# A change to a kernel

A Trainium2 kernel in raw Bass. Each change is traced through the code before it is run; then its result is given, and at the end why.

## The inputs

From the reference program:

~~~python
D_MODEL = 1024
BATCH = 1
SEQ = 256
DEPTH = 1
HQ_A = 8
HKV_A = 2
DH_A = 64
WINDOW = 128
BLOCK_A = 128
H_B = 4
DK_B = 128
DV_B = 256
GK_RANK = 16
GATE_NORMALIZER = 16.0
CHUNK_B = 64
SUB_B = 16
D_FF = 2816
CONV_W = 3
EPS = 1e-6
QA_W = HQ_A * DH_A
KVA_W = HKV_A * DH_A
QKB_W = H_B * DK_B
VB_W = H_B * DV_B
SPLITS = (QA_W, KVA_W, KVA_W, QKB_W, QKB_W, VB_W, VB_W, GK_RANK, D_MODEL, D_MODEL)
IN_W = QA_W + 2 * KVA_W + 2 * QKB_W + 2 * VB_W + GK_RANK + 2 * D_MODEL
DEPTH_2 = 2
N_EVEN = (DEPTH_2 + 1) // 2
N_ODD = DEPTH_2 // 2
POOL_WINDOWS = (2, 4, 8, 16)
POOL_GROUPS = len(POOL_WINDOWS)
POOL_GROUP_DIM = D_MODEL // POOL_GROUPS
SSM_EXPAND = 2
SSM_D_INNER = SSM_EXPAND * D_MODEL
SSM_HEAD_DIM = 64
SSM_N_HEADS = SSM_D_INNER // SSM_HEAD_DIM
SSM_N_GROUPS = 8
SSM_HEADS_PER_GROUP = SSM_N_HEADS // SSM_N_GROUPS
SSM_D_STATE = 128
SSM_CONV = 4
SSM_CHUNK = 128
SSM_BC_DIM = SSM_N_GROUPS * SSM_D_STATE
SSM_CONV_DIM = SSM_D_INNER + 2 * SSM_BC_DIM
N_EXPERTS = 8
def setup_inputs(seed=0):
    out = dict(first_inputs(seed))
    for name, value in second_inputs(seed + 1).items():
        if name != "x":
            out[name + "_2"] = value
    return out
def setup_inputs(seed=0):
    import zlib
    import numpy as np
    out = dict(_drawn_inputs(seed))
    spreads = {}
    factors = {'q_norm_g': 2.897, 'k_norm_g': 3.176, 'sinks': 9.761, 'conv_b': 2.866}
    for name, (base, spread) in spreads.items():
        noise = np.random.default_rng([zlib.crc32(name.encode()), seed]).standard_normal(out[name].shape)
        drawn = base * np.exp(spread * noise) if base else spread * noise
        out[name] = jnp.asarray(drawn.astype(out[name].dtype))
    for name, factor in factors.items():
        out[name] = (out[name] * factor).astype(out[name].dtype)
    return out
~~~

## The kernel

This version passes the check below. Parts that the changes do not touch are left out, as marked.

~~~python
import concourse.bass as bass
from concourse import mybir
from contextlib import ExitStack
F32 = mybir.dt.float32
F32R = mybir.dt.float32r
BF16 = mybir.dt.bfloat16
I32 = mybir.dt.int32
ALU = mybir.AluOpType
ACT = mybir.ActivationFunctionType
AX = mybir.AxisListType
P = 128
S = 256
T = S // P
D = 1024
DC = D // P
EPS, SSM_EPS = 1e-6, 1e-5
QA, KVA, QKB, VB, GKR = 512, 128, 512, 1024, 16
DH, HKV, GQ = 64, 2, 4
HB, DKB, DVB = 4, 128, 256
# ... lines 20 to 34 left out
NE, FE = 8, 3584
MAX_TASKS = NE + (2 * S - NE) // P
UC = 2048
RAW, SPL = 6, 3
WB = 512
def schedule():
    first, at = {}, 0
    for name, n in (("in", 24), ("wa", 2), ("wb", 4), ("wo", 4), ("ffn0", 33), ("pool", 1), ("ffn1", 33),
                    ("dt", 1), ("xbc", 16), ("z", 8), ("sout", 8), ("moe", 0)):
        first[name] = at
        at += n
    return first
UNIT = schedule()
# ... lines 48 to 59 left out
def bcast(ap, axis, n):
    a = ap.unsqueeze(axis)
    shape = list(a.shape)
    shape[axis] = n
    return a.to_broadcast(shape)
def block_kernel(nc, I, out, stop="all"):
    ctx = ExitStack()
    with ctx:
        def sb(name, shape, dt=F32):
            return ctx.enter_context(nc.sbuf_tensor(name, shape, dt))
        def sem(name):
            return ctx.enter_context(nc.semaphore(name))
        def rows(w):
            return w.rearrange("(k p) n -> p k n", p=P)
# ... lines 74 to 84 left out
        x_v = I["x"][0].rearrange("(t p) d -> p t d", p=P)
# ... lines 86 to 92 left out
        a1_hi = nc.alloc_sbuf_tensor_at("a1_hi", [P, DC, S], F32R, offset=A1_AT)
        a1_lo = nc.alloc_sbuf_tensor_at("a1_lo", [P, DC, S], F32R, offset=A1_AT + 4 * DC * S)
# ... lines 95 to 97 left out
        vec = sb("vec", [P, 3 * P])
# ... lines 99 to 104 left out
        wr = sb("wr", [P, DC, NE])
        tasks = sb("tasks", [1, 16], I32)
        ident, upper, lower, ones = (cst[:, k * P:(k + 1) * P] for k in range(4))
        amask = cst[:, 4 * P:6 * P]
        iota_row, iota_col = cst[:, 6 * P:7 * P], cst[:, 7 * P:7 * P + 1]
        wgk = sm[0:GKR, 0:8, :].rearrange("p a b -> p (a b)")
        sinks, dt_bias, a_log, d_skip = rowv[:, 0:8], rowv[:, 8:40], rowv[:, 40:72], rowv[:, 72:104]
        ss, sd, rstd = stat[:, 0:2], stat[:, 2:4], stat[:, 4:6]
        def region(at, *dims):
            n = 1
            for d in dims:
                n *= d
            v = arena[:, at:at + n]
            if len(dims) == 2:
                v = v.rearrange("p (a b) -> p a b", a=dims[0])
            if len(dims) == 3:
                v = v.rearrange("p (a b c) -> p a b c", a=dims[0], b=dims[1])
            return v
        V_MIX, V_FFN, V_CB, V_CW, V_BGK, V_G2, V_QG, V_KG, VA_N = 0, 8, 16, 38, 104, 108, 110, 111, 112
        V_POOL, V_DENSE, V_SSD, V_MOE, V_GN, V_SCB = (P + n for n in (0, 8, 16, 24, 32, 48))
        VB_N = 80
        V_SCW = 2 * P
        TMP = 11808
# ... lines 128 to 140 stand in the diff
        tile_done = sem("tile_done")
        N_CONST = 10 + 4 * 7
        class Chain:
            def __init__(self, eng, name, rounds=0, per=0):
                self.eng, self.sem, self.n, self.base, self.per = eng, sem(name), 0, rounds, per
            def link(self, ins):
                self.n += 1
                ins.then_inc(self.sem, 1)
                self.eng.wait_ge(self.sem, self.base * self.per + self.n)
# ... lines 150 to 154 left out
        PHASES = ["mix", "ffn0", "pool", "ffn1", "ssd", "all"]
        level = PHASES.index(stop)
        UPD = {"mix": 4, "ffn0": 8, "pool": 12, "ffn1": 16, "ssd": 20}
        def used(u, rounds=0):
            return RAW * rounds + u + 1
        def load(sp, u, src, rounds=0, part=None):
            if u >= RAW:
                sp.wait_ge(lo_done, RAW * rounds + u - RAW + 1)
            k, n = src.shape[-2], src.shape[-1]
            dst = raw[:, u % RAW, 0:k * n].rearrange("p (k n) -> p k n", k=k) if part is None else part
            return sp.dma_start(dst, src).then_inc(raw_full[u % RAW], 16)
        LAST = [UNIT["ffn0"], UNIT["pool"], UNIT["ffn1"], UNIT["dt"], UNIT["moe"], UNIT["moe"] + 1000][level]
        def split_hi(act, u, rounds=0):
            if u >= LAST:
                return
            act.wait_ge(raw_full[u % RAW], 16 * rounds + 16 * (u // RAW + 1))
            if u >= SPL:
                act.wait_ge(unit_used, RAW * rounds + u - SPL + 1)
            for part in (slice(0, UC // 2), slice(UC // 2, UC)):
                nc.scalar.activation(w_hi[:, u % SPL, part], raw[:, u % RAW, part], ACT.Copy).then_inc(hi_done, 1)
        def split_lo(dve, u, rounds=0):
            if u >= LAST:
                return
            for n, part in enumerate((slice(0, UC // 2), slice(UC // 2, UC))):
                dve.wait_ge(hi_done, 2 * RAW * rounds + 2 * u + n + 1)
                last = nc.vector.tensor_tensor(w_lo[:, u % SPL, part], raw[:, u % RAW, part],
                                               w_hi[:, u % SPL, part].bitcast(F32), ALU.subtract)
            last.then_inc(lo_done, 1)
# ... lines 183 to 186 left out
        def mm_rows(pe, u, banks, rounds=0, n=WB, halves=(0, 1), turn=None, middle=None):
            for half in halves:
                pe.wait_ge(lo_done, RAW * rounds + u + half + 1)
                slot = (u + half) % SPL
                for k in range(4):
# ... lines 192 to 194 left out
                    for t in range(T):
                        cols = slice(k * n, (k + 1) * n)
                        last = mm3(banks[t][:, 0:n], a0_hi[:, kc, t * P:(t + 1) * P], a0_lo[:, kc, t * P:(t + 1) * P],
# ... lines 198 to 201 left out
        def mm_cols(pe, u, outs, rounds=0, n=WB, turn=None):
            for half in range(2):
                pe.wait_ge(lo_done, RAW * rounds + u + half + 1)
                slot = (u + half) % SPL
                for k in range(4):
                    kc = 4 * half + k
                    if turn:
                        pe.wait_ge(turn_lo, 2 * TURN[turn] + kc + 1)
                    for f in range(n // P):
                        cols = slice(k * n + f * P, k * n + (f + 1) * P)
# ... lines 212 to 222 stand in the diff
                        mm = mm3(banks[2 * t + half][:, :], lh, ll, w_hi[:, slot, cols], w_lo[:, slot, cols],
                                 first and k == 0, last_one and k == nk - 1)
            mm.then_inc(unit_used, 1)
        def mm_down_last(pe, u, src_hi, src_lo, banks, nk=2):
            pe.wait_ge(lo_done, u + 1)
            slot = u % SPL
            for t in range(T):
                for k in range(nk):
                    lh, ll = src_hi[:, k, t * P:(t + 1) * P], src_lo[:, k, t * P:(t + 1) * P]
                    for half in range(2):
                        cols = slice(k * D + half * 512, k * D + (half + 1) * 512)
                        mm = mm3(banks[2 * t + half][:, :], lh, ll, w_hi[:, slot, cols], w_lo[:, slot, cols],
                                 False, k == nk - 1)
                mm.then_inc(unit_used if t else tile_done, 1)
        def sqrt_table(act):
            nc.scalar.activation(stat[:, 6:7], ident[:, 0:1], ACT.Sqrt)
        NORMS = ["mix", "ffn0", "pool", "ffn1", "ssd", "moe", "final"]
# ... lines 240 to 249 stand in the diff
                nc.scalar.activation(sd[:, t:t + 1], ss[:, t:t + 1], ACT.Sqrt, scale=1.0 / D, bias=EPS).then_inc(sq_sum, 1)
        def norm_dve(dve, name, chain):
            n = NORMS.index(name)
# ... lines 253 to 257 left out
        TURN_BANK = {"mix": 2, "ffn0": 2, "ffn1": 2, "ssd": 2, "pooled": 0, "yb": 4, "y": 0, "moe": 0}
# ... lines 259 to 261 left out
        def turn_norm_pe(pe, name, done):
            for t in range(T):
                pe.wait_ge(h_ready, T * NORMS.index(name) + t + 1)
                for b in range(4):
                    for c in (b, b + 4):
                        last = nc.tensor.transpose(turn_at(name, c)[:, t * P:(t + 1) * P], h[:, t, c * P:(c + 1) * P], ident)
                    if t == T - 1:
                        last.then_inc(done, 1)
        def turn_gain_pe(pe, name, src, chunks):
# ... lines 271 to 279 left out
        def turn_act(act, name, dst_hi, chunks, bank=0):
            for b in range(chunks // 2):
                act.wait_ge(turned, TURN[name] + b + 1)
                nc.scalar.activation(dst_hi(2 * b, 2), ps[bank + b][:, :].rearrange("p (c s) -> p c s", c=2),
                                     ACT.Copy).then_inc(turn_hi, 2)
        def turn_gain_act(act, name, dst_hi, chunks, gain):
            for c in range(chunks):
# ... lines 287 to 291 left out
                nc.scalar.activation(dst_hi(c, 1), turn_at(name, c), ACT.Copy, scale=vec[:, g:g + 1]).then_inc(turn_hi, 1)
# ... lines 293 to 322 left out
        def tiles(v):
# ... lines 324 to 370 left out
        at_ss, at_sd, at_n, at_T, at_c = (sem("at_" + k) for k in ("ss", "sd", "n", "T", "c"))
        at_sc, at_m, at_e, at_pt, at_pc, at_o, at_y = (sem("at_" + k) for k in ("sc", "m", "e", "pt", "pc", "o", "y"))
        gl_T, gl_c, gl_g, gl_y, gl_l, gl_b = (sem("gl_" + k) for k in ("T", "c", "g", "y", "l", "b"))
        gl_d, gl_e, gl_p, gl_a, gl_m = (sem("gl_" + k) for k in ("d", "e", "p", "a", "m"))
        gl_i, gl_x, gl_k, gl_kT, gl_kc, gl_s, gl_sc, gl_o, gl_ss, gl_sd, gl_r, gl_on, gl_yb = (
            sem("gl_" + k) for k in ("i", "x", "k", "kT", "kc", "s", "sc", "o", "ss", "sd", "r", "on", "yb"))
        br_g, br_a, br_m = sem("br_g"), sem("br_a"), sem("br_m")
        f_one, f_tap, f_conv, f_silu, f_mult, f_hi, f_lo, f_vec = (
            sem("f_" + k) for k in ("one", "tap", "conv", "silu", "mult", "hi", "lo", "vec"))
        pl_band, pl_ready = sem("pl_band"), sem("pl_ready")
        fin_done = sem("fin_done")
        sd_y, sd_l, sd_dta, sd_acs, sd_te, sd_ex = (sem("sd_" + k) for k in ("y", "l", "dta", "acs", "te", "ex"))
        c_vec, c_tap, c_one, c_two, c_conv, c_silu = (sem("c_" + k) for k in ("vec", "tap", "one", "two", "conv", "silu"))
        xt_ps, xt_act, xt_dve, zs_done = sem("xt_ps"), sem("xt_act"), sem("xt_dve"), sem("zs_done")
        st_skip, st_xd, st_seg, st_ex, st_cb, st_w, st_y, st_s, st_sc, st_acc = (
            sem("st_" + k) for k in ("skip", "xd", "seg", "ex", "cb", "w", "y", "s", "sc", "acc"))
        sy_gated, sy_done = sem("sy_gated"), sem("sy_done")
        r_T, r_h, r_lg, r_m, r_e, r_g, r_rank, r_tab, r_diag, r_bc = (
            sem("r_" + k) for k in ("T", "h", "lg", "m", "e", "g", "rank", "tab", "diag", "bc"))
        m_pk, m_gather, m_ahi, m_alo, m_silu, m_mult, m_tr, m_phi, m_plo, m_y_done, m_scat = (
            sem("m_" + k) for k in ("p", "gather", "ahi", "alo", "silu", "mult", "tr", "phi", "plo", "y", "scat"))
        m_yhi, m_gates = sem("m_yhi"), sem("m_gates")
        up_tail = sem("up_tail")
        pool_in = sem("pool_in")
        @block.gpsimd
        def _(pool):
            n = [0]
            def link(ins):
                n[0] += 1
                ins.then_inc(s_const, 1)
                pool.wait_ge(s_const, n[0])
# ... lines 402 to 438 left out
            if level >= PHASES.index("pool"):
                pool.wait_ge(x_new, UPD["mix"])
                K = Chain(pool, "band_chain")
                for g in range(4):
                    w = 2 << g
                    first, across, second = (p_band[:, g, k * P:(k + 1) * P] for k in range(3))
# ... lines 445 to 455 left out
                pool.dma_start(p_scale, I["pool_scale_2"].to_broadcast([P, D])).then_inc(pool_in, 16)
            if level >= 4:
# ... lines 458 to 461 left out
                pool.wait_ge(s_rowv, 64)
# ... lines 463 to 476 left out
            if level >= PHASES.index("all"):
                pool.wait_ge(x_new, UPD["ssd"])
                pool.dma_start(fin_w, I["final_norm_w_2"].unsqueeze(0).to_broadcast([P, D])).then_inc(pool_in, 16)
# ... lines 480 to 485 left out
                with pool.Fori(0, n_tasks) as i:
                    L.again(i, 3)
                    pool.wait_ge(x_new, 4 * i + UPD["ssd"])
                    nc.gpsimd.tensor_tensor(slots, slots, m_128.to_broadcast([P, 2 * T]), ALU.subtract)
# ... lines 490 to 502 left out
                                                       ALU.is_equal)
                    L.link(last)
                    nc.gpsimd.tensor_tensor(m_p, m_p, m_pt, ALU.add).then_inc(m_pk, 1)
# ... lines 506 to 516 stand in the diff
            def ffn(f):
                u0 = UNIT[f"ffn{f}"]
                gate, up, down = ffn_gate_v[f], ffn_up_v[f], ffn_down_v[f]
                def two(u, src, cols, rounds=0):
                    for half in range(2):
                        load(sp, u + half, src[:, 4 * half:4 * half + 4, cols], rounds)
                two(u0, gate, slice(0, WB))
                two(u0 + 2, up, slice(0, WB))
                with sp.Fori(0, 4) as i:
                    two(u0 + 4, gate, bass.ds(i * WB + WB, WB), i)
                    for half in range(2):
                        load(sp, u0 + 6 + half, down[:, bass.ds(4 * i + 2 * half, 2), :], i)
                    two(u0 + 8, up, bass.ds(i * WB + WB, WB), i)
                views = [raw[:, (u0 + 28 + half) % RAW, :].rearrange("p (k n) -> p k n", k=4) for half in range(2)]
                for half in range(2):
                    sp.wait_ge(lo_done, u0 + 28 + half - RAW + 1)
                    sp.dma_start(views[half][:, :, 256:512], up[:, 4 * half:4 * half + 4, 5 * WB:FF]
                                 ).then_inc(up_tail, 16)
                sp.wait_ge(up_tail, 32 * (f + 1))
                for half in range(2):
                    load(sp, u0 + 28 + half, gate[:, 4 * half:4 * half + 4, 5 * WB:FF],
                         part=views[half][:, :, 0:256])
                for k in range(3):
                    load(sp, u0 + 30 + k, down[:, 16 + 2 * k:18 + 2 * k, :])
# ... lines 541 to 564 left out
            if level >= 5:
                M0 = UNIT["moe"]
                sp.wait_ge(r_tab, 1)
                n_tasks = sp.value_load(tasks[0:1, 15:16], min_val=1, max_val=MAX_TASKS)
                def moe_load(u, src, rounds):
                    sp.wait_ge(lo_done, RAW * rounds + (M0 + u - RAW + 1))
                    sp.dma_start(raw[:, (M0 + u) % RAW, :].rearrange("p (k n) -> p k n", k=src.shape[-2]),
                                 src).then_inc(raw_full[(M0 + u) % RAW], 16)
                with sp.Fori(0, n_tasks) as i:
                    e = sp.value_load(tasks[0:1, bass.ds(i, 1)], min_val=0, max_val=NE - 1)
                    def two(u, src, cols, rounds):
                        for half in range(2):
                            moe_load(u + half, src[:, bass.ds(e, 1), 4 * half:4 * half + 4, cols]
# ... lines 578 to 584 left out
                    with sp.Fori(1, 7) as j:
# ... lines 586 to 590 left out
            if level < 5:
                sp.wait_ge(x_new, 4 * (level + 1))
                sp.dma_start(out_v, x[:, :, :]).then_inc(s_out, 16)
            else:
                sp.wait_ge(fin_done, 1)
                sp.dma_start(out_v, fin_o).then_inc(s_out, 16)
            sp.wait_ge(s_out, 16)
# ... lines 598 to 638 stand in the diff
                    g = V_QG if c < 4 else V_KG
                    last = nc.scalar.activation(at_qkT[:, c, :], ps[4 + c // 2][:, (c % 2) * S:(c % 2 + 1) * S], ACT.Copy,
                                                scale=vec[:, g:g + 1])
# ... lines 642 to 651 left out
            def at_copy_weights(step):
                act.wait_ge(at_pt, step + 1)
                for k in range(at_width(step) // P):
                    last = nc.scalar.activation(at_s[step][:, k * 512:(k + 1) * 512], ps[AT_BANKS[step][k]][:, :], ACT.Copy)
                last.then_inc(at_pc, 1)
            def gl_copy_lr():
                act.wait_ge(gl_T, 1)
                nc.scalar.activation(g_lrT[0:GKR, :, :], ps[7][0:GKR, 0:S].rearrange("p (t i) -> p t i", t=T),
                                     ACT.Copy).then_inc(gl_c, 1)
            def gl_copy_turned(k):
                act.wait_ge(gl_T, 2 + k)
                src = ps[7][:, :].rearrange("p (h i) -> p h i", h=HB)
# ... lines 664 to 680 left out
            def gl_copy_kd():
                act.wait_ge(gl_kT, 1)
                nc.scalar.activation(g_kdT, ps[6][:, :].rearrange("p (h i) -> p h i", h=HB), ACT.Copy).then_inc(gl_kc, 1)
            def gl_copy_state():
                act.wait_ge(gl_s, 1)
                for k in range(2):
                    last = nc.scalar.activation(g_s0[:, 2 * k:2 * k + 2, :],
                                                ps[6 + k][:, :].rearrange("p (h e) -> p h e", h=2), ACT.Copy)
# ... lines 689 to 696 left out
                nc.scalar.activation(stat[:, 28 + 4 * t:32 + 4 * t], stat[:, 8 + 4 * t:12 + 4 * t], ACT.Sqrt,
                                     scale=1.0 / DVB, bias=EPS).then_inc(gl_sd, 1)
            for w in range(24):
# ... lines 700 to 706 stand in the diff
                if w == 5:
                    at_copy_turned()
                if w == 8:
# ... lines 710 to 736 left out
                if w == 21:
                    gl_copy_state()
                    act.wait_ge(z_dve, 8)
# ... lines 740 to 743 left out
                if w % 2:
# ... lines 745 to 747 left out
                    nc.scalar.activation(z[:, 0, cols], ps[2 * (i % 2)][:, 0:cols.stop - cols.start],
                                         ACT.Copy).then_inc(z_act, 1)
# ... lines 750 to 753 left out
            act.wait_ge(z_dve, 12)
            act.wait_ge(z_act, 12)
# ... lines 756 to 763 left out
            def ffn(f):
# ... lines 765 to 774 left out
                def step(us, rounds, gate_unit, i, nf=4, dst=0, hi=True):
# ... lines 776 to 794 left out
                    nc.scalar.activation(a1_hi[:, dst:dst + nf, :], f_p[:, 0:nf, :], ACT.Copy).then_inc(f_hi, 1)
# ... lines 796 to 809 left out
            if level >= 4:
# ... lines 811 to 843 left out
                for r in range(0, 10, 2):
                    act.wait_ge(xt_ps, r + 1)
                    nc.scalar.activation(xt_dst(r), ps[r % 4][:, :], ACT.Copy).then_inc(xt_act, 1)
# ... lines 847 to 853 left out
                for k in range(2 * NG):
# ... lines 855 to 864 left out
                    if k % 2 == 0:
                        act.wait_ge(st_s, k // 2 + 1)
                        nc.scalar.activation(s_st, ps[6][:, 0:256].rearrange("p (r e) -> p r e", r=HPG),
                                             ACT.Copy).then_inc(st_sc, 1)
# ... lines 869 to 875 left out
            if level >= 5:
# ... lines 877 to 899 left out
                def product_hi(n, at=0):
                    act.wait_ge(m_tr, n + 1)
                    nc.scalar.activation(a1_hi[:, at:at + 4, 0:P], ps[0][:, :].rearrange("p (c s) -> p c s", c=4),
                                         ACT.Copy).then_inc(m_phi, 1)
# ... lines 904 to 912 left out
                def task_hi(i, more):
# ... lines 914 to 925 left out
                    if more:
                        split_hi(act, M0, n + 1)
                        split_hi(act, M0 + 1, n + 1)
                    act.wait_ge(m_gates, i + 1)
                    act.wait_ge(unit_used, RAW * n + (M0 + 6))
                    for k in range(2):
                        nc.scalar.activation(y_hi[:, 4 * k:4 * k + 4, :], ps[4 + k][:, :].rearrange("p (c s) -> p c s", c=4),
                                             ACT.Copy, scale=m_gate).then_inc(m_yhi, 1)
                def first_silu(n):
                    split_hi(act, M0 + 2, n)
                    split_hi(act, M0 + 3, n)
                    act.wait_ge(unit_used, used(M0 + 1, n))
                    silu()
                    split_hi(act, M0 + 4, n)
                    split_hi(act, M0 + 5, n)
# ... lines 941 to 948 left out
                norm_act(act, "final", C)
        @block.vector
        def _(dve):
# ... lines 952 to 961 stand in the diff
                for t in range(T):
                    r = stat[:, 28 + 10 * t:38 + 10 * t]
                    for j in range(HKV):
                        nc.vector.tensor_tensor(at_qn[:, t, 0:QA].rearrange("p (c j d) -> p j c d", j=HKV, d=DH)[:, j],
                                                z[:, t, j * S:(j + 1) * S].rearrange("p (c d) -> p c d", d=DH),
                                                bcast(r[:, 4 * j:4 * j + 4], 2, DH), ALU.mult)
                    last = nc.vector.tensor_tensor(at_qn[:, t, QA:640].rearrange("p (j d) -> p j d", d=DH),
                                                   z[:, t, C_KA:C_VA].rearrange("p (j d) -> p j d", d=DH),
                                                   bcast(r[:, 8:10], 2, DH), ALU.mult)
# ... lines 971 to 986 left out
            def at_divide(t):
# ... lines 988 to 991 left out
                nc.vector.tensor_tensor(ya[:, t, :].rearrange("p (h d) -> p h d", d=DH),
                                        ps[AT_OUT][:, :].rearrange("p (h d) -> p h d", d=DH),
                                        bcast(rs, 2, DH), ALU.mult).then_inc(at_y, 1)
            def at_squares():
                dve.wait_ge(z_act, 2)
                dve.wait_ge(z_dve, 2)
                dve.wait_ge(s_rowv, 64)
                C.link(nc.vector.tensor_tensor(at_sq, z[:, :, 0:640], z[:, :, 0:640], ALU.mult))
                nc.vector.tensor_reduce(stat[:, 8:28].rearrange("p (t h) -> p t h", t=T),
                                        at_sq.rearrange("p t (h d) -> p t h d", d=DH), AX.X, ALU.add).then_inc(at_ss, 1)
# ... lines 1002 to 1018 left out
            def gl_diag(t):
                dve.wait_ge(gl_a, t + 1)
                nc.vector.tensor_tensor(g_acc[:, t], ps[7][:, :].rearrange("p (h i) -> p h i", h=HB),
                                        bcast(ident, 1, HB), ALU.mult).then_inc(gl_m, 1)
# ... lines 1023 to 1033 left out
            def gl_norm(t):
                dve.wait_ge(gl_sd, t + 1)
                r = stat[:, 28 + 4 * t:32 + 4 * t]
                C.link(nc.vector.reciprocal(r, r))
                for k in range(2):
                    last = (nc.vector.tensor_tensor(
                        g_o[:, t, k * 512:(k + 1) * 512].rearrange("p (h e) -> p h e", h=2),
                        ps[4 + 2 * t + k][:, :].rearrange("p (h e) -> p h e", h=2),
                        bcast(r[:, 2 * k:2 * k + 2], 2, DVB), ALU.mult))
                C.link(last)
                dve.wait_ge(gl_r, 1)
                nc.vector.tensor_tensor(g_o[:, t], g_o[:, t], z[:, t, C_RB:C_RB + VB], ALU.mult).then_inc(gl_yb, 1)
            for w in range(24):
# ... lines 1047 to 1052 left out
                    gl_diag(0)
                if 13 <= w < 20:
                    gl_take(2 * m - 2)
                split_lo(dve, u0 + w + 2)
# ... lines 1057 to 1062 stand in the diff
                    at_maximum(0)
                    at_maximum(1)
                if w == 10:
                    at_divide(0)
# ... lines 1067 to 1083 left out
                    nc.vector.tensor_tensor(g_kd, g_k[:, 0], g_kd, ALU.mult)
                    nc.vector.tensor_tensor(g_qs, g_q[:, 1], g_qs, ALU.mult).then_inc(gl_k, 1)
                if w == 20:
# ... lines 1087 to 1099 stand in the diff
                split_lo(dve, u0 + u)
            dve.wait_ge(br_g, 1)
            dve.wait_ge(unit_used, used(u0 + 1))
# ... lines 1103 to 1108 left out
            for u in range(4, 8):
                split_lo(dve, u0 + u)
            dve.wait_ge(br_a, 1)
            dve.wait_ge(br_g, 2)
            for t in range(T):
                if t == 0:
                    dve.wait_ge(tile_done, 1)
                else:
                    dve.wait_ge(unit_used, used(UNIT["wb"] + 3))
# ... lines 1118 to 1136 left out
            def pool_tables():
                dve.wait_ge(s_const, N_CONST)
# ... lines 1139 to 1146 left out
            def ffn(f):
# ... lines 1148 to 1151 left out
                def step(us, rounds, up_unit, i, nf=4, dst=0):
                    if f == 0:
                        for w in range(CONV_W):
                            nc.vector.tensor_copy(taps[:, w, 0:nf], vec[:, bass.ds(i * 4 + (V_CW + w * FFC), nf)])
                        nc.vector.tensor_copy(taps[:, 4, 0:nf], vec[:, bass.ds(i * 4 + V_CB, nf)]).then_inc(f_vec, 1)
# ... lines 1157 to 1184 left out
                    nc.vector.tensor_tensor(a1_lo[:, dst:dst + nf, :], f_p[:, 0:nf, :],
                                            a1_hi[:, dst:dst + nf, :].bitcast(F32), ALU.subtract).then_inc(f_lo, 1)
# ... lines 1187 to 1197 left out
            if level >= 2:
# ... lines 1199 to 1202 left out
                for t in range(T):
                    if t == 0:
                        dve.wait_ge(tile_done, 4)
                    else:
                        dve.wait_ge(unit_used, used(UNIT["pool"]))
# ... lines 1208 to 1214 left out
            if level >= 4:
# ... lines 1216 to 1220 left out
                nc.vector.tensor_tensor(lgt.rearrange("p (t h) -> p t h", t=T),
                                        ps[6][:, 0:T * NH].rearrange("p (t h) -> p t h", t=T),
                                        bcast(dt_bias, 1, T), ALU.add).then_inc(sd_y, 1)
# ... lines 1224 to 1229 left out
                def block_taps(blk):
                    for w in range(SCONV):
                        nc.vector.tensor_copy(taps[:, w, 0:4], vec[:, bass.ds(blk * 4 + (V_SCW + w * XBCC), 4)])
                    nc.vector.tensor_copy(taps[:, 4, 0:4], vec[:, bass.ds(blk * 4 + V_SCB, 4)]).then_inc(c_vec, 1)
# ... lines 1234 to 1306 left out
            if level >= 5:
# ... lines 1308 to 1386 left out
                def product_lo(n, at=0):
                    dve.wait_ge(m_phi, n + 1)
                    nc.vector.tensor_tensor(a1_lo[:, at:at + 4, 0:P], ps[0][:, :].rearrange("p (c s) -> p c s", c=4),
                                            a1_hi[:, at:at + 4, 0:P].bitcast(F32), ALU.subtract).then_inc(m_plo, 1)
# ... lines 1391 to 1437 left out
                for u in range(2, 6):
                    split_lo(dve, M0 + u)
                product(0, used(M0 + 3))
                with dve.Fori(0, n_last) as i:
                    task_lo(i, True)
                    n = 7 * i + 7
                    for u in range(2):
                        split_lo(dve, M0 + u, n)
                    result_lo(i)
                    for u in range(2, 5):
                        split_lo(dve, M0 + u, n)
                    scatter_add(i)
                    split_lo(dve, M0 + 5, n)
# ... lines 1451 to 1456 left out
                for t in range(T):
                    last = nc.vector.scalar_tensor_tensor(fin_o[:, t, :], x[:, t, :], rstd[:, t:t + 1], fin_w,
                                                          ALU.mult, ALU.mult)
# ... lines 1460 to 1470 stand in the diff
                pe.wait_ge(at_n, 1)
                pe.wait_ge(z_act, 2)
                pe.wait_ge(z_dve, 2)
                for c in range(5):
                    for t in range(T):
                        at = (c % 2) * S + t * P
                        last = nc.tensor.transpose(ps[4 + c // 2][:, at:at + P], at_qn[:, t, c * P:(c + 1) * P], ident)
                last.then_inc(at_T, 1)
            def at_scores(step):
                t, j, w = step // 2, step % 2, at_width(step)
                rowsj = slice(j * DH, (j + 1) * DH)
# ... lines 1482 to 1511 left out
            def gl_turn_lr():
                pe.wait_ge(z_act, 3)
                pe.wait_ge(z_dve, 3)
# ... lines 1515 to 1517 left out
            def gl_gate(k):
                if k == 0:
                    pe.wait_ge(gl_c, 1)
                    pe.wait_ge(s_small, 32)
# ... lines 1522 to 1527 left out
            def gl_turn(k):
# ... lines 1529 to 1533 left out
                pe.wait_ge(z_act, 4 + kk)
                pe.wait_ge(z_dve, 4 + kk)
# ... lines 1536 to 1563 left out
            def gl_turn_kd():
                pe.wait_ge(gl_k, 1)
                for hh in range(HB):
                    last = nc.tensor.transpose(ps[6][:, hh * P:(hh + 1) * P], g_kd[:, hh, :], ident)
                last.then_inc(gl_kT, 1)
            def gl_state():
                pe.wait_ge(gl_kc, 1)
                pe.wait_ge(gl_m, T * LEVELS + 2)
                pe.wait_ge(z_act, 7)
                pe.wait_ge(z_dve, 7)
# ... lines 1574 to 1577 left out
            def gl_out(t):
# ... lines 1579 to 1582 left out
                for hh in range(HB):
                    o = ps[4 + 2 * t + hh // 2][:, (hh % 2) * DVB:(hh % 2 + 1) * DVB]
                    last = nc.tensor.matmul(o, g_acc[:, t, hh, :], z[:, t, C_VB + hh * DVB:C_VB + (hh + 1) * DVB],
                                            start=True, stop=(t == 0))
                    if t:
# ... lines 1588 to 1593 stand in the diff
                    gl_turn(0)
                if w == 9:
                    gl_turn(1)
# ... lines 1597 to 1601 left out
                    gl_level(2 * (w - 13) + 1)
                if w == 20:
                    gl_turn_kd()
# ... lines 1605 to 1612 stand in the diff
                    at_scores(1)
                if w == 7:
                    gl_gate(1)
# ... lines 1616 to 1642 left out
            for w in range(24):
                i = w // 2
                cols = block_cols(i)
                if w % 2 == 0 and i >= 2:
                    pe.wait_ge(z_act, i - 1)
                    pe.wait_ge(z_dve, i - 1)
# ... lines 1649 to 1658 stand in the diff
            pe.wait_ge(turn_lo, 2 * (TURN["yb"] + 4))
            for k in range(3):
                mm_down(pe, UNIT["wb"] + k, a0_hi[:, 2 * k:2 * k + 2], a0_lo[:, 2 * k:2 * k + 2], ps[4:8], k == 0, False)
            mm_down_last(pe, UNIT["wb"] + 3, a0_hi[:, 6:8], a0_lo[:, 6:8], ps[4:8])
            pe.wait_ge(br_a, 1)
            for t in range(T):
                for half in range(2):
                    pe.wait_ge(br_m, 2 * t + half + 1)
                    for b in (2 * half, 2 * half + 1):
                        for c in (2 * b, 2 * b + 1):
                            at = (c % 2) * S + t * P
                            last = nc.tensor.transpose(ps[b][:, at:at + P], merged[:, t, c * P:(c + 1) * P], ident)
                        if t == T - 1:
                            last.then_inc(turned, 1)
            for k in range(4):
                pe.wait_ge(turn_lo, 2 * (TURN["merged"] + k + 1))
                at = slice(2 * k, 2 * k + 2)
                if k < 3:
                    mm_down(pe, UNIT["wo"] + k, a1_hi[:, at], a1_lo[:, at], ps[4:8], k == 0, False)
                else:
                    mm_down_last(pe, UNIT["wo"] + k, a1_hi[:, at], a1_lo[:, at], ps[4:8])
# ... lines 1680 to 1949 left out
~~~

## The check

Each version is built for the chip and then run in the instruction-level simulator with its race detector on. The run must end, and the outputs must be finite and agree with the reference within bounds. A version can fail by a data race, a semaphore race, a deadlock, NaN or inf, wrong values, a read of memory that it has not written, or a refusal by the build. The simulator fills memory that was never written with NaN and refuses most reads of bytes that still belong to an earlier tile. The race detector takes semaphore waits and drains, with what follows from them, as order. Queue order serves between TensorE's matmuls and transposes, except in the row-tile case below; on another engine it does not order a compute instruction's write after an earlier compute instruction's read, whatever the distance. It also counts as data races, when nothing orders them, two engines on one PSUM bank and 32-partition quadrant, reads included; two matmuls from different row tiles of one tiling mode into one bank and quadrant; and two Pool instructions in which different Q7 cores both read or both write the same 16 partitions, the cores being counted from each operand's start partition. A wait on an engine's compute instruction covers its earlier compute instructions. Most reads of SBUF or PSUM bytes last written under another tensor's name are refused, padding included.

## Change 1, to the kernel above

~~~diff
--- before.py
+++ after.py
@@ -128,13 +128,14 @@
         z = region(0, T, IN_W)
         h = region(TMP, T, D)
         junk = region(TMP + T * D, D)
-        vrow = region(0, 3, P)
+        vrow = region(TMP + 3072, 3, P)
         ps = [ctx.enter_context(nc.psum_tensor(f"ps{b}", [P, 512], F32)) for b in range(8)]
         raw_full = [sem(f"raw_full{k}") for k in range(RAW)]
         hi_done, lo_done, unit_used = sem("hi_done"), sem("lo_done"), sem("unit_used")
         s_x, s_vrow, s_rowv, s_small = sem("s_x"), sem("s_vrow"), sem("s_rowv"), sem("s_small")
         s_const, s_out = sem("s_const"), sem("s_out")
         s_vecT, s_vec = sem("s_vecT"), sem("s_vec")
+        s_mixrow = sem("s_mixrow")
         x_new, sq_sum, h_ready = sem("x_new"), sem("sq_sum"), sem("h_ready")
         turned, turn_hi, turn_lo = sem("turned"), sem("turn_hi"), sem("turn_lo")
         z_act, z_dve = sem("z_act"), sem("z_dve")
@@ -212,11 +213,13 @@
                         last = mm3(outs[f], w_hi[:, slot, cols], w_lo[:, slot, cols], a0_hi[:, kc, :], a0_lo[:, kc, :],
                                    kc == 0 and f % 2 == 0, kc == DC - 1)
                 last.then_inc(unit_used, 1)
-        def mm_down(pe, u, src_hi, src_lo, banks, first, last_one, rounds=0, tiles=T, nk=2):
+        def mm_down(pe, u, src_hi, src_lo, banks, first, last_one, rounds=0, tiles=T, nk=2, second_tile=None):
             pe.wait_ge(lo_done, RAW * rounds + u + 1)
             slot = u % SPL
             for k in range(nk):
                 for t in range(tiles):
+                    if second_tile and k == 0 and t == 1:
+                        second_tile()
                     lh, ll = src_hi[:, k, t * P:(t + 1) * P], src_lo[:, k, t * P:(t + 1) * P]
                     for half in range(2):
                         cols = slice(k * D + half * 512, k * D + (half + 1) * 512)
@@ -240,10 +243,11 @@
         def norm_act(act, name, chain):
             n = NORMS.index(name)
             if name == "mix":
-                act.wait_ge(s_x, 16)
-            else:
-                sqrt_table(act)
+                act.wait_ge(s_const, 4)
+            sqrt_table(act)
             for t in range(T):
+                if name == "mix":
+                    act.wait_ge(s_x, 16 * (t + 1))
                 if name not in ("mix", "final"):
                     act.wait_ge(x_new, 4 * n - 2 + 2 * t)
                 chain.link(nc.scalar.activation(junk, x[:, t, :], ACT.Square, accum_out=ss[:, t:t + 1]))
@@ -506,11 +510,40 @@
                     L.close()
         @block.sync
         def _(sp):
-            sp.dma_start(x[:, :, :], x_v).then_inc(s_x, 16)
+            sp.dma_start(vrow[0:8, 0, :], I["ln_mix_g"][0].rearrange("(c p) -> c p", p=P)).then_inc(s_mixrow, 16)
+            for t in range(T):
+                sp.dma_start(x[:, t, :], x_v[:, t, :]).then_inc(s_x, 16)
+            def row(group, at, src):
+                sp.dma_start(vrow[at:at + src.shape[0], group, :], src).then_inc(s_vrow, 16)
+            def as_rows(v):
+                return v.rearrange("(c p) -> c p", p=P)
+            def small_loads():
+                row(0, V_FFN, as_rows(I["ln_ffn_g"][0]))
+                row(0, V_CB, as_rows(I["conv_b"][0]))
+                row(0, V_CW, I["conv_w"][0].rearrange("w (c p) -> (w c) p", p=P))
+                row(0, V_BGK, as_rows(I["b_gk"][0]))
+                row(0, V_G2, as_rows(I["gla_norm_g"][0]))
+                for at, name in ((V_QG, "q_norm_g"), (V_KG, "k_norm_g")):
+                    for half in range(2):
+                        sp.dma_start(vrow[at:at + 1, 0, half * DH:(half + 1) * DH], I[name]).then_inc(s_vrow, 16)
+                row(1, V_POOL - P, as_rows(I["pool_norm_w_2"][0]))
+                row(1, V_DENSE - P, as_rows(I["dense_norm_w_2"][0]))
+                row(1, V_SSD - P, as_rows(I["ssd_norm_w_2"][0]))
+                row(1, V_MOE - P, as_rows(I["moe_norm_w_2"][0]))
+                row(1, V_GN - P, as_rows(I["ssd_gate_norm_w_2"][0]))
+                row(1, V_SCB - P, as_rows(I["ssd_conv_b_2"][0]))
+                row(2, 0, I["ssd_conv_w_2"][0].rearrange("w (c p) -> (w c) p", p=P))
+                for dst, name in ((sinks, "sinks"), (dt_bias, "ssd_dt_bias_2"), (a_log, "ssd_a_log_2"),
+                                  (d_skip, "ssd_d_2")):
+                    sp.dma_start(dst, I[name].to_broadcast([P, dst.shape[1]])).then_inc(s_rowv, 16)
+                sp.dma_start(wgk, I["w_gk_up"][0]).then_inc(s_small, 16)
+                sp.dma_start(wr[:, :, :], rows(I["moe_w_router_2"][0])).then_inc(s_small, 16)
             u0 = UNIT["in"]
             for i in range(12):
                 for half in range(2):
                     load(sp, u0 + 2 * i + half, w_in_v[:, 4 * half:4 * half + 4, block_cols(i)])
+                if i == 1:
+                    small_loads()
             for name, src, n in (("wa", wa_v, 2), ("wb", wb_v, 4), ("wo", wo_v, 4)):
                 for k in range(n):
                     load(sp, UNIT[name] + k, src[:, 2 * k:2 * k + 2, :])
@@ -598,41 +631,19 @@
         @block.scalar
         def _(act):
             C = Chain(act, "act_chain")
-            def row(group, at, src):
-                act.dma_start(vrow[at:at + src.shape[0], group, :], src).then_inc(s_vrow, 16)
-            def as_rows(v):
-                return v.rearrange("(c p) -> c p", p=P)
-            row(0, V_MIX, as_rows(I["ln_mix_g"][0]))
-            row(0, V_FFN, as_rows(I["ln_ffn_g"][0]))
-            row(0, V_CB, as_rows(I["conv_b"][0]))
-            row(0, V_CW, I["conv_w"][0].rearrange("w (c p) -> (w c) p", p=P))
-            row(0, V_BGK, as_rows(I["b_gk"][0]))
-            row(0, V_G2, as_rows(I["gla_norm_g"][0]))
-            for at, name in ((V_QG, "q_norm_g"), (V_KG, "k_norm_g")):
-                for half in range(2):
-                    act.dma_start(vrow[at:at + 1, 0, half * DH:(half + 1) * DH], I[name]).then_inc(s_vrow, 16)
-            row(1, V_POOL - P, as_rows(I["pool_norm_w_2"][0]))
-            row(1, V_DENSE - P, as_rows(I["dense_norm_w_2"][0]))
-            row(1, V_SSD - P, as_rows(I["ssd_norm_w_2"][0]))
-            row(1, V_MOE - P, as_rows(I["moe_norm_w_2"][0]))
-            row(1, V_GN - P, as_rows(I["ssd_gate_norm_w_2"][0]))
-            row(1, V_SCB - P, as_rows(I["ssd_conv_b_2"][0]))
-            row(2, 0, I["ssd_conv_w_2"][0].rearrange("w (c p) -> (w c) p", p=P))
-            for dst, name in ((sinks, "sinks"), (dt_bias, "ssd_dt_bias_2"), (a_log, "ssd_a_log_2"),
-                              (d_skip, "ssd_d_2")):
-                act.dma_start(dst, I[name].to_broadcast([P, dst.shape[1]])).then_inc(s_rowv, 16)
-            act.dma_start(wr[:, :, :], rows(I["moe_w_router_2"][0])).then_inc(s_small, 16)
-            act.dma_start(wgk, I["w_gk_up"][0]).then_inc(s_small, 16)
             norm_act(act, "mix", C)
             act.wait_ge(s_vecT, 1)
-            nc.scalar.activation(vec[:, 0:VA_N], ps[7][:, 0:VA_N], ACT.Copy)
-            nc.scalar.activation(vec[:, P:P + VB_N], ps[7][:, P:P + VB_N], ACT.Copy)
-            nc.scalar.activation(vec[:, 2 * P:3 * P], ps[7][:, 2 * P:3 * P], ACT.Copy).then_inc(s_vec, 1)
+            nc.scalar.activation(vec[:, 0:8], ps[7][:, 0:8], ACT.Copy).then_inc(s_vec, 1)
+            split_hi(act, UNIT["in"])
             act.wait_ge(s_vec, 1)
             turn_gain_act(act, "mix", chunks_of(a0_hi), DC, lambda c: V_MIX + c)
+            def copy_vectors():
+                act.wait_ge(s_vecT, 2)
+                nc.scalar.activation(vec[:, 8:VA_N], ps[7][:, 8:VA_N], ACT.Copy)
+                nc.scalar.activation(vec[:, P:P + VB_N], ps[7][:, P:P + VB_N], ACT.Copy)
+                nc.scalar.activation(vec[:, 2 * P:3 * P], ps[7][:, 2 * P:3 * P], ACT.Copy).then_inc(s_vec, 1)
             u0 = UNIT["in"]
-            for u in range(2):
-                split_hi(act, u0 + u)
+            split_hi(act, u0 + 1)
             def at_copy_turned():
                 act.wait_ge(at_T, 1)
                 for c in range(5):
@@ -700,7 +711,10 @@
                 if w == 7:
                     gl_copy_lr()
                 split_hi(act, u0 + w + 2)
+                if w == 2:
+                    copy_vectors()
                 if w == 4:
+                    act.wait_ge(s_vec, 2)
                     act.wait_ge(at_ss, 1)
                     nc.scalar.activation(stat[:, 28:48], stat[:, 8:28], ACT.Sqrt, scale=1.0 / DH, bias=EPS).then_inc(at_sd, 1)
                     C.link(nc.scalar.mul(vec[:, V_QG:V_QG + 1], vec[:, V_QG:V_QG + 1], DH ** -0.5))
@@ -952,10 +966,10 @@
             C = Chain(dve, "dve_chain")
             norm_dve(dve, "mix", C)
             dve.wait_ge(s_vec, 1)
+            split_lo(dve, UNIT["in"])
             turn_gain_dve(dve, "mix", chunks_of(a0_hi), chunks_of(a0_lo), DC, lambda c: V_MIX + c)
             u0 = UNIT["in"]
-            for u in range(2):
-                split_lo(dve, u0 + u)
+            split_lo(dve, u0 + 1)
             def at_norm():
                 dve.wait_ge(at_sd, 1)
                 C.link(nc.vector.reciprocal(stat[:, 28:48], stat[:, 28:48]))
@@ -1057,6 +1071,7 @@
                 if w == 4:
                     at_norm()
                 if w == 7:
+                    dve.wait_ge(s_vec, 2)
                     gl_bias(0)
                     dve.wait_ge(at_n, 1)
                     C.link(nc.vector.tensor_scalar(at_nsink, sinks, -1.0, None, ALU.mult))
@@ -1087,13 +1102,13 @@
                     turn_dve(dve, "ya", chunks_of(a1_hi), chunks_of(a1_lo), 4, 4)
                 if w == 22:
                     gl_norm(0)
-                if w == 23:
-                    gl_norm(1)
                 if w % 2:
                     i = w // 2
                     cols = block_cols(i)
                     dve.wait_ge(unit_used, used(u0 + w))
                     nc.vector.tensor_copy(z[:, 1, cols], ps[2 * (i % 2) + 1][:, 0:cols.stop - cols.start]).then_inc(z_dve, 1)
+                if w == 23:
+                    gl_norm(1)
             turn_gain_dve(dve, "yb", chunks_of(a0_hi), chunks_of(a0_lo), DC, lambda c: V_G2 + c % 2)
             u0 = UNIT["wa"]
             for u in range(2, 4):
@@ -1460,11 +1475,16 @@
                 last.then_inc(fin_done, 1)
         @block.tensor
         def _(pe):
-            pe.wait_ge(s_const, N_CONST)
-            pe.wait_ge(s_vrow, 16 * 17)
-            nc.tensor.transpose(ps[7][:, 0:VA_N], vrow[0:VA_N, 0, :], ident[0:VA_N, 0:VA_N])
-            nc.tensor.transpose(ps[7][:, P:P + VB_N], vrow[0:VB_N, 1, :], ident[0:VB_N, 0:VB_N])
-            nc.tensor.transpose(ps[7][:, 2 * P:3 * P], vrow[:, 2, :], ident).then_inc(s_vecT, 1)
+            pe.wait_ge(s_const, 4)
+            pe.wait_ge(s_mixrow, 16)
+            nc.tensor.transpose(ps[7][:, 0:8], vrow[0:8, 0, :], ident[0:8, 0:8]).then_inc(s_vecT, 1)
+            def turn_vectors():
+                pe.wait_ge(s_const, N_CONST)
+                pe.wait_ge(s_vrow, 16 * 16)
+                pe.wait_ge(s_vec, 1)
+                nc.tensor.transpose(ps[7][:, 0:VA_N], vrow[0:VA_N, 0, :], ident[0:VA_N, 0:VA_N])
+                nc.tensor.transpose(ps[7][:, P:P + VB_N], vrow[0:VB_N, 1, :], ident[0:VB_N, 0:VB_N])
+                nc.tensor.transpose(ps[7][:, 2 * P:3 * P], vrow[:, 2, :], ident).then_inc(s_vecT, 1)
             turn_norm_pe(pe, "mix", turned)
             u0 = UNIT["in"]
             def at_turn():
@@ -1588,6 +1608,8 @@
                         last = nc.tensor.matmul(o, g_qs[:, hh, :], g_s0[:, hh, :], start=False, stop=True)
                 last.then_inc(gl_o, 1)
             def in_middle(w):
+                if w == 5:
+                    at_turn()
                 if w == 7:
                     gl_gate(0)
                 if w == 8:
@@ -1605,8 +1627,8 @@
                 if w == 21:
                     gl_out(0)
             def at_end(w):
-                if w == 4:
-                    at_turn()
+                if w == 1:
+                    turn_vectors()
                 if w == 6:
                     gl_turn_lr()
                     at_scores(0)
@@ -1649,10 +1671,14 @@
                 mm_rows(pe, u0 + 2 * i, ps[2 * (i % 2):2 * (i % 2) + 2], 0, cols.stop - cols.start, (w % 2,),
                         "mix" if i == 0 else None, lambda: in_middle(w))
                 at_end(w)
-            pe.wait_ge(z_act, 12)
-            pe.wait_ge(z_dve, 12)
+            def last_block_out():
+                pe.wait_ge(z_act, 12)
+                pe.wait_ge(z_dve, 12)
+            pe.wait_ge(z_act, 11)
+            pe.wait_ge(z_dve, 11)
             for k in range(2):
-                mm_down(pe, UNIT["wa"] + k, a1_hi[:, 2 * k:2 * k + 2], a1_lo[:, 2 * k:2 * k + 2], ps[0:4], k == 0, k == 1)
+                mm_down(pe, UNIT["wa"] + k, a1_hi[:, 2 * k:2 * k + 2], a1_lo[:, 2 * k:2 * k + 2], ps[0:4], k == 0, k == 1,
+                        second_tile=last_block_out if k == 0 else None)
                 if k == 0:
                     pe.wait_ge(gl_yb, T)
                     turn_gain_pe(pe, "yb", g_o, DC)
~~~

### Trace

1. Hunks in order.
- `vrow` moves from arena column 0 to `TMP + 3072`; new semaphore `s_mixrow`.
- `mm_down` gains `second_tile`, called at k=0, t=1.
- `norm_act("mix")` waits `s_const` 4, runs `sqrt_table`, then waits `s_x` 16*(t+1) per tile.
- Sync: one `x` DMA becomes two on `s_x`. The gain row goes on `s_mixrow`. The small loads move from Scalar to sync, after the units of i=1.
- Scalar: only `vec[:, 0:8]` is copied at first, unit 0 is split earlier, `copy_vectors` runs at w=2, and `s_vec` 2 is awaited at w=4.
- Vector: unit 0 is split earlier, `s_vec` 2 is awaited at w=7, and `gl_norm(1)` moves behind the last z copy.
- TensorE: a small first transpose into ps[7], `turn_vectors` at the end of w=1, `at_turn` in the middle of w=5, and the last-block waits divided into 11 and 12.

2. Does the new `vrow` overlap live data? `IN_W` = 512+256+1024+2048+16+2048 = 5904, so z ends at 2*5904 = 11808 = `TMP`. `h` takes TMP..TMP+2047 and `junk` TMP+2048..TMP+3071. `vrow` takes TMP+3072..TMP+3455, disjoint from all three. The move is needed, because z block 0 may be written before the late small rows are consumed. The arena size and the other regions are in left-out lines.

3. Are all rows of `vrow` written before `turn_vectors`? Group 0: mix 0..7 (`s_mixrow`), FFN 8..15, CB 16..37, CW 38..103, BGK 104..107, G2 108..109, QG 110 and KG 111 in two halves each. Group 1: 0..79. Group 2: 128 rows. The count on `s_vrow` is 5 + 4 + 6 + 1 = 16 DMAs, matching `pe.wait_ge(s_vrow, 16 * 16)`, a full total. `s_mixrow` was awaited earlier on the same engine. Complete.

4. Other small loads: `s_rowv` still gets four increments for 64, and `s_small` two for 32, both totals, so swapping `wgk` and `wr` does not alter `pe.wait_ge(s_small, 32)`.

5. Does `s_const` 4 cover `ident`? Pool's `link` waits after every constant, so count 4 means exactly the first four are finished. Which they are is left out, so this is not decided here. `sqrt_table` writes `stat[:, 6:7]`, and the Square behind it writes `junk` and `ss`, which do not overlap.

6. The `x` load. The lines are `for t in range(T): sp.dma_start(x[:, t, :], x_v[:, t, :]).then_inc(s_x, 16)`. For t=0 sync issues x[:,0,:], +16; for t=1 it issues x[:,1,:], +16, with no wait between. On Scalar, t=0: `act.wait_ge(s_x, 16)`, then Square reads x[:,0,:]. t=1: wait 32, a total. Can the wait for 16 be met by something other than the first DMA? Both are in flight on one semaphore. The Trainium skill's DMA page says that completion is not FIFO per issuing engine, and that with two DMAs sharing a semaphore the later one's early engine increments can fill the count while the first has not landed. For example, 9 from tile 0 and 7 from tile 1 give 16. No printed line closes this: the second DMA is not gated by any wait on `s_x`.

7. Does the passing code use such partial waits? `raw_full` has one semaphore per slot, and a slot is reloaded only after `lo_done`; `s_vrow`, `s_rowv`, `s_small` and `up_tail` are awaited at totals. The wait for 16 in the old text covered a single DMA. The new intermediate wait is thus a different kind. Its consequence is a wait that different increments can meet, and a Square that may read tile 0 before it has landed.

8. ps[7]: the first transpose writes columns 0..7 and gives `s_vecT` 1. Scalar copies them and gives `s_vec` 1. `turn_vectors` waits `s_vec` 1 before rewriting the bank, then gives `s_vecT` 2; `copy_vectors` waits 2 and gives `s_vec` 2. The next user, `gl_turn_lr` at the end of w=6, waits `z_act` 3, signalled at w=5 after that copy. Ordered. The `vec[:, 8:]` writes do not touch the 0..7 that both mix gain loops read.

9. Deadlock around w=1..5? PE's w=1 end needs the small rows, issued before sync's first gated load (u=6). Scalar at w=2 splits unit 4, needing `unit_used` 2, then waits `s_vecT` 2, which comes after PE's w=1: satisfiable. At w=4 Scalar's `s_vec` 2 is its own earlier increment. `at_turn` in the middle of w=5 waits `at_n`, produced by Vector at w=4 after `at_sd`. Scalar's w=4 split of unit 6 needs `unit_used` 4, available before PE's w=5. `at_copy_turned` on Scalar at w=5 comes after split of unit 7, needing `unit_used` 5, which is unit 4. No cycle.

10. Early splits: Scalar splits unit 0, then does the mix gain, then unit 1; Vector mirrors that. `hi_done` reaches 2 then 4 and `lo_done` 1 then 2, in unit order. TensorE's transposes precede and do not depend on them.

11. Tail: block 10 uses ps[0:2], block 11 ps[2:4]. `mm_down` at t=0 writes banks 0 and 1 after `z_act`/`z_dve` 11; `last_block_out` waits 12 before t=1 writes banks 2 and 3. k=1 comes later. Correct. `gl_norm(1)` reads ps[6:8] and z; the copy ahead of it reads ps[3], and `gl_yb` T is awaited only after k=0 of `wa`. No cycle.

12. Weighing: the restructuring mostly closes. The fault met first is the intermediate wait on `s_x`, at the very start of the run. The underlying data race on x[:,0,:] has the same root, and the semaphore finding describes it directly. The remaining doubt is whether the checker treats two DMAs of one queue as ordered. The forecast is a semaphore race on `s_x`.

Verdict before the run: it fails with a semaphore race (chance of passing: 30 in 100).

### Result

The version failed with a semaphore race.

~~~text
SemaphoreRace: Activation (I-887) waits for semaphore $109 s_x >= 16, which can be met by SP (I-381) (incremented it to 16) and also by SP (I-382) (incremented it to 32): on hardware the wait may pass after either.
~~~

## Trying a fix

Step 6 found this fault: the `s_x` >= 16 of Activation I-887 can be met through SP I-381 or SP I-382, the two tile loads. Each load needs a full-total wait; tile 0 joins `s_mixrow` (total 32), so no semaphore is added.

~~~diff
--- before.py
+++ after.py
@@ -248,5 +248,5 @@
             for t in range(T):
                 if name == "mix":
-                    act.wait_ge(s_x, 16 * (t + 1))
+                    act.wait_ge(s_x if t else s_mixrow, 16 if t else 32)
                 if name not in ("mix", "final"):
                     act.wait_ge(x_new, 4 * n - 2 + 2 * t)
@@ -513,5 +513,5 @@
             sp.dma_start(vrow[0:8, 0, :], I["ln_mix_g"][0].rearrange("(c p) -> c p", p=P)).then_inc(s_mixrow, 16)
             for t in range(T):
-                sp.dma_start(x[:, t, :], x_v[:, t, :]).then_inc(s_x, 16)
+                sp.dma_start(x[:, t, :], x_v[:, t, :]).then_inc(s_x if t else s_mixrow, 16)
             def row(group, at, src):
                 sp.dma_start(vrow[at:at + src.shape[0], group, :], src).then_inc(s_vrow, 16)
@@ -1477,5 +1477,5 @@
         def _(pe):
             pe.wait_ge(s_const, 4)
-            pe.wait_ge(s_mixrow, 16)
+            pe.wait_ge(s_mixrow, 32)
             nc.tensor.transpose(ps[7][:, 0:8], vrow[0:8, 0, :], ident[0:8, 0:8]).then_inc(s_vecT, 1)
             def turn_vectors():
~~~

The gain row and tile 0 give `s_mixrow` exactly 32, awaited in full by TensorE and Scalar; tile 1 alone gives `s_x` 16. No partial count remains among them, and both tiles still load without a wait between. TensorE's first transpose now also needs tile 0, which closes no cycle. The remaining risk is a second fault: whether `s_const` 4 covers `ident`, or a left-out reader of the moved `vrow` space. Chance of passing: 77 in 100.

The patched version passed the check.

The pass confirms the cause. The patch cures the fault: 32 on `s_mixrow` and 16 on `s_x` are full totals, and both tiles still load with no wait between them. It adds two orders that the change does not need: TensorE's first transpose now waits for tile 0 as well as the gain row, and Scalar's first Square waits for the gain row as well as tile 0. One semaphore per tile in `norm_act` and the sync loop would avoid both. The patched version was not run on a chip.

## Why change 1 failed

A wait below the total that DMAs in flight together can add to one semaphore does not tell which has landed. The rule comes from the message and from the Trainium skill's DMA page: engines finish independently, and completion is not FIFO per issuing engine. Before the change one DMA carried the whole of `x`, so 16 was its total. On a chip the Square of tile 0 could read rows that have not landed, and give a wrong norm for them (not run).

The trace in hindsight. The forecast of the trace was right, and by the real cause. Step 6 decided it, and step 7 rightly set the wait apart from waits on totals. The result settles the doubt in step 12 for this wait: the checker does not take the increments of these two DMAs of one queue on `s_x` as landing in order. Step 5 left open which constants `s_const` 4 covers, and step 2 the arena size, both on left-out lines; the patched version keeps both and passes, which settles them for the check. Steps 9 and 11 lean on partly hidden queue code, and the same pass supports them.

To carry over. When one DMA is divided into several on the same semaphore, check every wait below the new total. A partial count is sound when the later DMA's increments are ordered after that wait, or after the increments that it counts. Otherwise increments of either DMA can meet it, and that wait needs a semaphore on which its count is the full total.
